# FFN down projection: the last two hidden blocks merged into one Strassen-type product, with their buffers moved to other tags

A Trainium2 kernel in Tile, reviewed for correctness before it was run.

## The reference

~~~python
import math
import jax, jax.numpy as jnp
from jax import lax
import numpy as np
D_MODEL = 1024
BATCH = 1
SEQ = 512
DEPTH = 2
EPS = 1e-6
D_FF = 2816
Q_BLOCK = 128
NUM_BUCKETS = 32
MAX_DISTANCE = 1024
ROPE_THETA = 10000.0
NEG_BIG = -1e30
DIFF_HEADS = 4
DIFF_QK_DIM = 32
DIFF_V_DIM = 64
DIL_HEADS = 6
DIL_HEAD_DIM = 64
DIL_PATTERNS = ((128, 1), (512, 4), (2048, 16))
MLA_HEADS = 6
MLA_Q_RANK = 256
MLA_KV_RANK = 128
MLA_NOPE_DIM = 64
MLA_ROPE_DIM = 32
MLA_V_DIM = 64
DIFF_WIDTH = DIFF_HEADS * DIFF_V_DIM
DIL_WIDTH = DIL_HEADS * DIL_HEAD_DIM
MLA_WIDTH = MLA_HEADS * MLA_V_DIM
MIX_WIDTH = DIFF_WIDTH + DIL_WIDTH + MLA_WIDTH
BIAS_HEADS = DIFF_HEADS + DIL_HEADS
IN_SIZES = (DIFF_HEADS * 2 * DIFF_QK_DIM, DIFF_HEADS * 2 * DIFF_QK_DIM, DIFF_WIDTH,
            DIL_WIDTH, DIL_WIDTH, DIL_WIDTH,
            MLA_Q_RANK, MLA_KV_RANK + MLA_ROPE_DIM)
IN_WIDTH = sum(IN_SIZES)
kernel_name = 'hybrid_parallel_diff_dilated_mla_encoder'
def rms_norm(x, g):
    xf = x.astype(jnp.float32)
    y = xf * lax.rsqrt(jnp.mean(xf * xf, axis=-1, keepdims=True) + EPS)
    return (y * g.astype(jnp.float32)).astype(x.dtype)
def swiglu(x, wg, wu, wd):
    return (jax.nn.silu(x @ wg) * (x @ wu)) @ wd
def t5_bucket(rel):
    half = NUM_BUCKETS // 2
    max_exact = half // 2
    n = jnp.abs(rel)
    nf = jnp.maximum(n, 1).astype(jnp.float32)
    large = max_exact + (jnp.log(nf / max_exact) / math.log(MAX_DISTANCE / max_exact)
                         * (half - max_exact)).astype(jnp.int32)
    large = jnp.minimum(large, half - 1)
    return jnp.where(rel > 0, half, 0) + jnp.where(n < max_exact, n, large)
def rope(x, pos):
    half = x.shape[-1] // 2
    inv = ROPE_THETA ** (-jnp.arange(half, dtype=jnp.float32) / half)
    ang = pos.astype(jnp.float32)[:, None] * inv[None, :]
    cos, sin = jnp.cos(ang), jnp.sin(ang)
    x1, x2 = x[..., :half], x[..., half:]
    return jnp.concatenate([x1 * cos - x2 * sin, x1 * sin + x2 * cos], axis=-1).astype(x.dtype)
def diff_attention(q, k, v, lam, lambda_init, subln_g, bias_table):
    B, H, S, _, dk = q.shape
    dv = v.shape[-1]
    nblk = S // Q_BLOCK
    qb = q.reshape(B, H, nblk, Q_BLOCK, 2, dk).transpose(2, 0, 1, 3, 4, 5)
    kpos = jnp.arange(S)
    scale = dk ** -0.5
    table = bias_table.astype(jnp.float32)
    def block(args):
        qi, start = args
        rel = kpos[None, :] - (start + jnp.arange(Q_BLOCK))[:, None]
        bias = jnp.moveaxis(table[t5_bucket(rel)], -1, 0)
        logits = jnp.einsum('bhqcd,bhkcd->cbhqk', qi, k).astype(jnp.float32) * scale + bias
        p = jax.nn.softmax(logits, axis=-1)
        a = p[0] - lam * p[1]
        return jnp.einsum('bhqk,bhkd->bhqd', a.astype(v.dtype), v)
    starts = jnp.arange(nblk, dtype=jnp.int32) * Q_BLOCK
    out = lax.map(block, (qb, starts))
    out = out.transpose(1, 2, 0, 3, 4).reshape(B, H, S, dv)
    return rms_norm(out, subln_g) * (1.0 - lambda_init)
def dilated_branch(q, k, v, window, dil, bias_table):
    B, H, S, d = q.shape
    R = window // (2 * dil)
    L = S // dil
    nb = -(-L // R)
    Lp = nb * R
    def to_sub(t):
        return t.reshape(B, H, L, dil, d).transpose(0, 1, 3, 2, 4)
    pad_q = ((0, 0), (0, 0), (0, 0), (0, Lp - L), (0, 0))
    pad_kv = ((0, 0), (0, 0), (0, 0), (R, Lp - L + R), (0, 0))
    qb = jnp.pad(to_sub(q), pad_q).reshape(B, H, dil, nb, R, d)
    def bands(t):
        tb = jnp.pad(to_sub(t), pad_kv).reshape(B, H, dil, nb + 2, R, d)
        return jnp.concatenate([tb[:, :, :, :-2], tb[:, :, :, 1:-1], tb[:, :, :, 2:]], axis=4)
    kb, vb = bands(k), bands(v)
    qi = jnp.arange(nb)[:, None] * R + jnp.arange(R)[None, :]
    kj = jnp.arange(nb)[:, None] * R - R + jnp.arange(3 * R)[None, :]
    rel = kj[:, None, :] - qi[:, :, None]
    valid = (jnp.abs(rel) <= R) & (kj[:, None, :] >= 0) & (kj[:, None, :] < L)
    bias = jnp.moveaxis(bias_table.astype(jnp.float32)[t5_bucket(rel * dil)], -1, 0)
    logits = jnp.einsum('bhrnqd,bhrnkd->bhrnqk', qb, kb).astype(jnp.float32) * (d ** -0.5)
    logits = jnp.where(valid, logits + bias[None, :, None], NEG_BIG)
    m = jnp.max(logits, axis=-1, keepdims=True)
    e = jnp.exp(logits - m)
    s = jnp.sum(e, axis=-1, keepdims=True)
    out = jnp.einsum('bhrnqk,bhrnkd->bhrnqd', (e / s).astype(v.dtype), vb)
    lse = (m + jnp.log(s))[..., 0]
    out = out.reshape(B, H, dil, Lp, d)[:, :, :, :L].transpose(0, 1, 3, 2, 4).reshape(B, H, S, d)
    lse = lse.reshape(B, H, dil, Lp)[:, :, :, :L].transpose(0, 1, 3, 2).reshape(B, H, S)
    return out, lse
def dilated_attention(q, k, v, bias_table):
    outs, lses = [], []
    for window, dil in DIL_PATTERNS:
        o, l = dilated_branch(q, k, v, window, dil, bias_table)
        outs.append(o)
        lses.append(l)
    w = jax.nn.softmax(jnp.stack(lses, axis=0), axis=0)
    return jnp.sum(w[..., None] * jnp.stack(outs, axis=0).astype(jnp.float32), axis=0).astype(q.dtype)
def dense_attention(q, k, v):
    B, H, S, dq = q.shape
    nblk = S // Q_BLOCK
    qb = q.reshape(B, H, nblk, Q_BLOCK, dq).transpose(2, 0, 1, 3, 4)
    scale = dq ** -0.5
    def block(qi):
        logits = jnp.einsum('bhqd,bhkd->bhqk', qi, k).astype(jnp.float32) * scale
        p = jax.nn.softmax(logits, axis=-1)
        return jnp.einsum('bhqk,bhkd->bhqd', p.astype(v.dtype), v)
    out = lax.map(block, qb)
    return out.transpose(1, 2, 0, 3, 4).reshape(B, H, S, v.shape[-1])
def mla_mixer(q_down, kv_down, q_norm_g, q_up, kv_norm_g, kv_up, qn_g, kn_g):
    B, S, _ = q_down.shape
    qk_dim = MLA_NOPE_DIM + MLA_ROPE_DIM
    q = (rms_norm(q_down, q_norm_g) @ q_up).reshape(B, S, MLA_HEADS, qk_dim)
    c_kv = rms_norm(kv_down[..., :MLA_KV_RANK], kv_norm_g)
    k_rope = kv_down[..., MLA_KV_RANK:]
    kv = (c_kv @ kv_up).reshape(B, S, MLA_HEADS, MLA_NOPE_DIM + MLA_V_DIM)
    k = jnp.concatenate([kv[..., :MLA_NOPE_DIM],
                         jnp.broadcast_to(k_rope[:, :, None, :], (B, S, MLA_HEADS, MLA_ROPE_DIM))], axis=-1)
    v = kv[..., MLA_NOPE_DIM:].transpose(0, 2, 1, 3)
    q = rms_norm(q, qn_g).transpose(0, 2, 1, 3)
    k = rms_norm(k, kn_g).transpose(0, 2, 1, 3)
    pos = jnp.arange(S)
    q = jnp.concatenate([q[..., :MLA_NOPE_DIM], rope(q[..., MLA_NOPE_DIM:], pos)], axis=-1)
    k = jnp.concatenate([k[..., :MLA_NOPE_DIM], rope(k[..., MLA_NOPE_DIM:], pos)], axis=-1)
    out = dense_attention(q, k, v)
    return out.transpose(0, 2, 1, 3).reshape(B, S, MLA_WIDTH)
def setup_inputs(seed: int = 0) -> dict:
    key = jax.random.key(seed)
    keys = iter(jax.random.split(key, 32))
    L = DEPTH
    def w(shape, fan_in):
        return jax.random.normal(next(keys), shape, jnp.float32) * fan_in ** -0.5
    def g(shape):
        return 1.0 + 0.05 * jax.random.normal(next(keys), shape, jnp.float32)
    return {
        'x': jax.random.normal(next(keys), (BATCH, SEQ, D_MODEL), jnp.float32),
        'rel_bias': 0.5 * jax.random.normal(next(keys), (NUM_BUCKETS, BIAS_HEADS), jnp.float32),
        'ffn1_norm': g((L, D_MODEL)),
        'ffn1_wg': w((L, D_MODEL, D_FF), D_MODEL),
        'ffn1_wu': w((L, D_MODEL, D_FF), D_MODEL),
        'ffn1_wd': w((L, D_FF, D_MODEL), D_FF),
        'mix_norm': g((L, D_MODEL)),
        'w_in': w((L, D_MODEL, IN_WIDTH), D_MODEL),
        'diff_q_norm': g((L, DIFF_QK_DIM)),
        'diff_k_norm': g((L, DIFF_QK_DIM)),
        'diff_lambda': 0.1 * jax.random.normal(next(keys), (L, 4, DIFF_QK_DIM), jnp.float32),
        'diff_subln': g((L, DIFF_V_DIM)),
        'dil_q_norm': g((L, DIL_HEAD_DIM)),
        'dil_k_norm': g((L, DIL_HEAD_DIM)),
        'mla_q_norm': g((L, MLA_Q_RANK)),
        'mla_q_up': w((L, MLA_Q_RANK, MLA_HEADS * (MLA_NOPE_DIM + MLA_ROPE_DIM)), MLA_Q_RANK),
        'mla_kv_norm': g((L, MLA_KV_RANK)),
        'mla_kv_up': w((L, MLA_KV_RANK, MLA_HEADS * (MLA_NOPE_DIM + MLA_V_DIM)), MLA_KV_RANK),
        'mla_qn': g((L, MLA_NOPE_DIM + MLA_ROPE_DIM)),
        'mla_kn': g((L, MLA_NOPE_DIM + MLA_ROPE_DIM)),
        'w_o': w((L, MIX_WIDTH, D_MODEL), MIX_WIDTH),
        'ffn2_norm': g((L, D_MODEL)),
        'ffn2_wg': w((L, D_MODEL, D_FF), D_MODEL),
        'ffn2_wu': w((L, D_MODEL, D_FF), D_MODEL),
        'ffn2_wd': w((L, D_FF, D_MODEL), D_FF),
    }
def reference(x, rel_bias, ffn1_norm, ffn1_wg, ffn1_wu, ffn1_wd, mix_norm, w_in,
              diff_q_norm, diff_k_norm, diff_lambda, diff_subln, dil_q_norm, dil_k_norm,
              mla_q_norm, mla_q_up, mla_kv_norm, mla_kv_up, mla_qn, mla_kn, w_o,
              ffn2_norm, ffn2_wg, ffn2_wu, ffn2_wd):
    B, S, _ = x.shape
    split_points = [int(p) for p in np.cumsum(IN_SIZES)[:-1]]
    diff_bias = rel_bias[:, :DIFF_HEADS]
    dil_bias = rel_bias[:, DIFF_HEADS:]
    for l in range(DEPTH):
        lambda_init = 0.8 - 0.6 * math.exp(-0.3 * (l + 1))
        x = x + 0.5 * swiglu(rms_norm(x, ffn1_norm[l]), ffn1_wg[l], ffn1_wu[l], ffn1_wd[l])
        h = rms_norm(x, mix_norm[l])
        dq, dk, dv, lq, lk, lv, mq, mkv = jnp.split(h @ w_in[l], split_points, axis=-1)
        dq = rms_norm(dq.reshape(B, S, DIFF_HEADS, 2, DIFF_QK_DIM), diff_q_norm[l]).transpose(0, 2, 1, 3, 4)
        dk = rms_norm(dk.reshape(B, S, DIFF_HEADS, 2, DIFF_QK_DIM), diff_k_norm[l]).transpose(0, 2, 1, 3, 4)
        dv = dv.reshape(B, S, DIFF_HEADS, DIFF_V_DIM).transpose(0, 2, 1, 3)
        lp = diff_lambda[l].astype(jnp.float32)
        lam = jnp.exp(jnp.sum(lp[0] * lp[1])) - jnp.exp(jnp.sum(lp[2] * lp[3])) + lambda_init
        out_a = diff_attention(dq, dk, dv, lam, lambda_init, diff_subln[l], diff_bias)
        out_a = out_a.transpose(0, 2, 1, 3).reshape(B, S, DIFF_WIDTH)
        lq = rms_norm(lq.reshape(B, S, DIL_HEADS, DIL_HEAD_DIM), dil_q_norm[l]).transpose(0, 2, 1, 3)
        lk = rms_norm(lk.reshape(B, S, DIL_HEADS, DIL_HEAD_DIM), dil_k_norm[l]).transpose(0, 2, 1, 3)
        lv = lv.reshape(B, S, DIL_HEADS, DIL_HEAD_DIM).transpose(0, 2, 1, 3)
        out_b = dilated_attention(lq, lk, lv, dil_bias).transpose(0, 2, 1, 3).reshape(B, S, DIL_WIDTH)
        out_c = mla_mixer(mq, mkv, mla_q_norm[l], mla_q_up[l], mla_kv_norm[l], mla_kv_up[l], mla_qn[l], mla_kn[l])
        mix = jnp.concatenate([out_a, out_b, out_c], axis=-1)
        x = x + mix @ w_o[l]
        x = x + 0.5 * swiglu(rms_norm(x, ffn2_norm[l]), ffn2_wg[l], ffn2_wu[l], ffn2_wd[l])
    return x
_drawn_inputs = setup_inputs
def setup_inputs(seed=0):
    import zlib
    import numpy as np
    out = dict(_drawn_inputs(seed))
    spreads = {}
    factors = {'diff_q_norm': 2.886,
     'dil_q_norm': 8.0,
     'dil_k_norm': 8.0,
     'mla_q_norm': 8.0,
     'mla_kv_norm': 7.051,
     'mla_qn': 8.0,
     'mla_kn': 8.0}
    for name, (base, spread) in spreads.items():
        noise = np.random.default_rng([zlib.crc32(name.encode()), seed]).standard_normal(out[name].shape)
        drawn = base * np.exp(spread * noise) if base else spread * noise
        out[name] = __import__('jax').numpy.asarray(drawn.astype(out[name].dtype))
    for name, factor in factors.items():
        out[name] = (out[name] * factor).astype(out[name].dtype)
    return out
~~~

## The kernel before

This version passed the check below.

Parts that the change does not touch are left out, as marked.

~~~python
import math
from contextlib import ExitStack
import numpy as np
import concourse.bass as bass
import concourse.tile as tile
from concourse import mybir
from concourse.masks import make_identity
from concourse._compat import with_exitstack
F32 = mybir.dt.float32
F32R = mybir.dt.float32r
AF = mybir.ActivationFunctionType
ALU = mybir.AluOpType
AX = mybir.AxisListType
PSUM = bass.MemoryType.PSUM
DRAM = bass.MemoryType.DRAM
P = 128
D = 1024
S = 512
L = 2
FF = 2816
KD = D // P
NT = S // P
EPS = 1e-6
BIG = 3.0e38
DIFF_H, DIL_H, MLA_H = 4, 6, 6
HEADS = DIFF_H + DIL_H
C_DQ, C_DV, C_LQ, C_LV, C_MQ = 0, 512, 768, 1536, 1920
LAG_T, LAG_AV, PREP = 3, 5, 1
V_END, DIL_LATE, LATENT_END, LATENT_V, VALUES_END, OUT_END = 4, 27, 29, 34, 37, 65
ROOM = 3.5
FF_BLOCKS = (4, 4, 4, 4, 4, 2)
@with_exitstack
def encoder_kernel(ctx: ExitStack, tc, T: dict, out):
    nc = tc.nc
    cp = ctx.enter_context(tc.tile_pool(name="cp", bufs=1))
    wp = ctx.enter_context(tc.tile_pool(name="wp", bufs=1))
    ps = ctx.enter_context(tc.tile_pool(name="ps", bufs=2, space=PSUM))
    dr = ctx.enter_context(tc.tile_pool(name="dr", bufs=1, space=DRAM))
    uid = [0]
    def nm(s):
        uid[0] += 1
        return f"{s}_{uid[0]}"
    def bank(tag):
        return ps.tile([P, 512], F32, tag=tag, bufs=PS_BUFS[tag], name=nm("ps" + tag))
    PS_BUFS = {"A": 2, "B": 2, "C": 1, "D": 2, "E": 1}
    N_XG, N_A, N_RAW, N_W, N_QK, N_T = 16, 6, 10, 4, 8, 5
    Q = 2 * P
    def split(hi, lo, src, scale=None, eng=nc.vector):
        if scale is None:
            nc.scalar.activation(hi, src, AF.Copy)
            eng.tensor_tensor(out=lo, in0=src, in1=hi.bitcast(F32), op=ALU.subtract)
        else:
            nc.scalar.activation(hi, src, AF.Copy, scale=scale)
            nc.vector.scalar_tensor_tensor(
                out=lo, in0=src, scalar=scale, in1=hi.bitcast(F32), op0=ALU.mult, op1=ALU.subtract
            )
    def mm3(o, a, b, start=True, stop=True):
        n = len(a)
        for i in range(n):
            (ah, al), (bh, bl) = a[i], b[i]
            kw = {} if start and stop else {"skip_group_check": True}
            nc.tensor.matmul(o, ah, bh, start=(start and i == 0), stop=False, **kw)
            nc.tensor.matmul(o, ah, bl, start=False, stop=False, **kw)
            nc.tensor.matmul(o, al, bh, start=False, stop=(stop and i == n - 1), **kw)
    ident = cp.tile([P, P], F32, name="ident")
    make_identity(nc, ident)
    nhalf = cp.tile([P, 64], F32, name="nhalf")
    nc.gpsimd.memset(nhalf, -0.5)
# ... lines 69 to 73 left out
    G_COL = {}
# ... lines 75 to 77 left out
    def gain_columns(width, loads, eng):
        rows = cp.tile([P, P], F32, tag="sm", bufs=2, name=nm("grow"))
        nc.gpsimd.memset(rows, 1.0)
        cols = cp.tile([P, width], F32, name=nm("gT"))
# ... lines 82 to 87 left out
        pg = bank("E")
        nc.tensor.transpose(pg[:, :P], rows, ident)
        nc.vector.tensor_copy(cols, pg[:, :width])
    def big_rows(name):
# ... lines 92 to 97 left out
    H = D // 2
    X = [[cp.tile([P, H], F32, name=f"x{t}{d}") for d in range(2)] for t in range(NT)]
# ... lines 100 to 102 left out
    def x_transposed(k, tag):
        px = bank(tag)
        for t in range(NT):
            nc.tensor.transpose(px[:, t * P:(t + 1) * P], X[t][k // 4][:, k % 4 * P:(k % 4 + 1) * P], ident)
        return px
    sq = {}
    def square(t, d, junk):
        if "ssq" not in sq:
            sq["ssq"] = cp.tile([P, 2, NT], F32, tag="ssq", bufs=2, name=nm("ssq"))
        nc.scalar.activation(junk, X[t][d], AF.Square, accum_out=sq["ssq"][:, d, t:t + 1])
    def token_factor():
        ssq = sq.pop("ssq")
        r = cp.tile([P, NT], F32, tag="r", bufs=2, name=nm("r"))
# ... lines 116 to 118 left out
    def wraw(shape, dt=F32, tag="raw"):
        return wp.tile(list(shape), dt, tag=tag, bufs=N_RAW, name=nm(tag))
# ... lines 121 to 124 left out
    def wsplit(src, shape):
        h = wp.tile(list(shape), F32R, tag="whi", bufs=N_W, name=nm("whi"))
        lo = wp.tile(list(shape), F32R, tag="wlo", bufs=N_W, name=nm("wlo"))
# ... lines 128 to 130 left out
    def sums(c, eng=nc.vector):
# ... lines 132 to 136 left out
        eng.tensor_tensor(out=c[:, I_S4, :], in0=c[:, I_A12, :], in1=c[:, I_S2, :], op=ALU.subtract)
    class Seven:
        def __init__(self, ops, load, n, w, q3_first):
            self.ops, self.load, self.w, self.q3_first = ops, load, w, q3_first
            self.parts = [range(h, min(h + 2, n)) for h in range(0, n, 2)]
            self.raw, self.banks, self.opens = {}, {}, False
        def src(self, ij, h):
            return self.load(int(ij[0]) - 1, int(ij[1]) - 1, self.parts[h])
        def fetch(self, keys=("11", "21", "u1", "22", "u3")):
            for key in keys:
                ij, plus = {"u1": ("12", "11"), "u3": ("12", "22")}.get(key, (key, None))
                for h in range(len(self.parts)):
                    t = self.raw[key, h] = wload(self.src(ij, h), [P, len(self.parts[h]), self.w])
                    if plus:
                        nc.gpsimd.dma_start(t, self.src(plus, h), accum_op=ALU.add)
        def add(self, dst, a, b):
            for h in range(len(self.parts)):
                if (dst, h) not in self.raw:
                    self.raw[dst, h] = wraw([P, len(self.parts[h]), self.w])
                nc.vector.tensor_tensor(out=self.raw[dst, h], in0=self.raw[a, h], in1=self.raw[b, h], op=ALU.add)
        def seed(self, tag, t, src):
            o = self.banks[tag, t] = bank(tag)
            if self.opens and tag == "B":
                x = self.ops[0][0]
                nc.tensor.matmul(o, x[:, 0, :P], x[:, 0:2, :], start=True, stop=True)
            nc.scalar.activation(o[:, :self.w], src, AF.Copy, scale=-1.0)
        def multiply(self, i, key, tag, start, stop):
            w = []
            for h, ks in enumerate(self.parts):
                hi, lo = wsplit(self.raw[key, h], [P, len(ks), self.w])
                w += [(hi[:, j, :], lo[:, j, :]) for j in range(len(ks))]
            for t in range(2):
                if start:
                    self.banks[tag, t] = bank(tag)
                tk = slice(t * P, (t + 1) * P)
                mm3(
                    self.banks[tag, t][:, :self.w], [(h[:, i, tk], lo[:, i, tk]) for h, lo in self.ops], w,
                    start, stop,
                )
                yield t, self.banks[tag, t][:, :self.w]
        def run(self, done):
            for t, o in self.multiply(I_A11, "11", "A", True, False):
                self.seed("B", t, o)
            for t, o in self.multiply(I_A12, "21", "A", False, True):
                done("c11", t, o)
            yield
            for t, o in self.multiply(I_S1, "u1", "D", True, False):
                done("q5", t, o)
            self.add("u1", "u1", "22")
            for t, o in self.multiply(I_S2, "u1", "B", False, False):
                done("v", t, o)
            self.add("21", "u1", "21")
            for t, o in self.multiply(I_S3, "u3", "B", False, True):
                self.seed("A", t, o)
                done("w", t, o)
            last = [lambda: self.multiply(I_S4, "22", "D", False, True), lambda: self.multiply(I_A22, "21", "A", False, True)]
            names = ["q53", "c21"]
            for j in (0, 1) if self.q3_first else (1, 0):
                for t, o in last[j]():
                    done(names[j], t, o)
    def ffn(l, pre, fp, halves, last=False, first=False, aside=lambda: None):
        def tmp(shape=(P, 512)):
            return fp.tile(list(shape), F32, tag="t", bufs=N_T, name=nm("t"))
        def eight():
            return fp.tile([P, 8, Q], F32, tag="c8", bufs=2, name=nm("c8"))
        def operand(tag, bufs):
            return tuple(fp.tile([P, 7, Q], F32R, tag=tag, bufs=bufs, name=nm(tag)) for _ in range(2))
        def split7(op, c):
            h, lo = op
            nc.scalar.activation(h, c[:, :7, :], AF.Copy)
            nc.vector.tensor_tensor(out=lo, in0=c[:, :7, :], in1=h.bitcast(F32), op=ALU.subtract)
        wg = T[pre + "_wg"][l].rearrange("(k p) c -> p k c", p=P)
        wu = T[pre + "_wu"][l].rearrange("(k p) c -> p k c", p=P)
        wd = T[pre + "_wd"][l].rearrange("(j p) c -> p j c", p=P)
        def gate_up(m0, n):
            def load(i, j, ks):
                k = 4 * halves[ks[0] // 2] + 2 * i
                return (wg, wu)[j][:, k:k + 2, m0 * P:(m0 + n) * P]
            return Seven(xa, load, 4, n * P, False)
        def down(m0, n):
            def load(i, j, ks):
                return wd[:, m0 + i * n // 2 + ks[0]:m0 + i * n // 2 + ks[-1] + 1, j * H:(j + 1) * H]
            return Seven([operand("h7", 4) for _ in range(n // 2)], load, n // 2, H, True)
        def gate_up_done(w, hid):
            s = {}
            def silu(t, o):
                s["g", t] = tmp()
                nc.scalar.activation(s["g", t][:, :w], o, AF.Silu, scale=r[:, t:t + 1])
            def gated(t):
                y = hid[:, t, :w]
                nc.vector.scalar_tensor_tensor(
                    out=y, in0=y, scalar=r[:, t:t + 1], in1=s["g", t][:, :w], op0=ALU.mult, op1=ALU.mult
                )
            def done(what, t, o):
                u = 2 + t
                if what == "c11":
                    silu(t, o)
                elif what == "q5":
                    s["q5", t] = o
                elif what == "v":
                    nc.scalar.activation(hid[:, t, :w], o, AF.Copy)
                elif what == "w":
                    y = hid[:, u, :w]
                    nc.scalar.activation(y, o, AF.Copy)
                    nc.vector.tensor_tensor(out=y, in0=s["q5", t], in1=y, op=ALU.add)
                elif what == "q53":
                    y = hid[:, t, :w]
                    nc.vector.tensor_tensor(out=y, in0=o, in1=y, op=ALU.add)
                    gated(t)
                elif what == "c21":
                    silu(u, o)
                    gated(u)
            return done
        def down_done(final):
            def plus(t, d, o, end=True):
                x = X[t][d]
                nc.vector.scalar_tensor_tensor(out=x, in0=o, scalar=0.5, in1=x, op0=ALU.mult, op1=ALU.add)
                if final and end and not last:
                    square(t, d, tmp())
            def done(what, t, o):
                u = 2 + t
                if what == "c11":
                    plus(t, 0, o)
                elif what in ("q5", "w"):
                    plus(u, 1, o, what == "w")
                elif what in ("v", "q53"):
                    plus(t, 1, o, what == "q53")
                elif what == "c21":
                    plus(u, 0, o)
            return done
        def hidden_operand(dn, hid, n):
            for k in range(n // 2):
                c = eight()
                for i in range(2):
                    j = k + i * n // 2
                    pt = bank("CE"[i])
                    for t in range(NT):
                        nc.tensor.transpose(pt[:, t * P:(t + 1) * P], hid[:, t, j * P:(j + 1) * P], ident)
                    dst = c[:, I_A11:I_A21 + 1:I_A21, :] if i == 0 else c[:, I_A12:I_A22 + 1:I_A22 - I_A12, :]
                    nc.scalar.activation(dst, pt.rearrange("p (a q) -> p a q", a=2), AF.Copy)
                sums(c)
                split7(dn.ops[k], c)
        blocks, m0 = [], 0
        for n in FF_BLOCKS:
            blocks.append((m0, n))
            m0 += n
        downs = {0: down(*blocks[0])}
        xa = [operand("x7", 8) for _ in range(4)]
        ups = [gate_up(*b) for b in blocks]
        if first:
            load_x(0)
            ups[0].fetch(("11",))
            load_x(1)
            ups[0].fetch(("21", "u1", "22", "u3"))
        for j in range(4):
            h, lo = xa[j]
            ks = [4 * halves[j // 2] + 2 * i + j % 2 for i in range(2)]
            pts = [x_transposed(ks[i], "CDDEBBCD"[2 * j + i]) for i in range(2)]
            c = eight()
            for i in range(2):
                g = gcol(pre + "_norm", l, ks[i])
                split(h[:, i, :], lo[:, i, :], pts[i][:, :Q], g)
                dst = c[:, I_A11:I_A21 + 1:I_A21, :] if i == 0 else c[:, I_A12:I_A22 + 1:I_A22 - I_A12, :]
                nc.scalar.activation(dst, pts[i].rearrange("p (a q) -> p a q", a=2), AF.Copy, scale=g)
            sums(c)
            nc.scalar.activation(h[:, 2:, :], c[:, 2:7, :], AF.Copy)
            nc.vector.tensor_tensor(out=lo[:, 2:, :], in0=c[:, 2:7, :], in1=h[:, 2:, :].bitcast(F32), op=ALU.subtract)
        if first:
            for d in range(2):
                for t in range(NT):
                    square(t, d, tmp())
        r = token_factor()
        ups[0].opens = True
        def turn(i):
            hidden_operand(downs[i], hids[i], blocks[i][1])
        hids = {}
        nb = len(blocks)
        def run_up(i, between):
            if i == 2:
                aside()
            if not (first and i == 0):
                ups[i].fetch()
            hids[i] = fp.tile([P, NT, 512], F32, tag="c8", bufs=2, name=nm("hid"))
            w = blocks[i][1] * P
            for _ in ups[i].run(gate_up_done(w, hids[i])):
                between()
        def run_down(i, between=lambda: None):
            downs[i].fetch()
            for _ in downs[i].run(down_done(i == nb - 1)):
                between()
        def start_down(i):
            if i not in downs:
                downs[i] = down(*blocks[i])
            turn(i)
        run_up(0, lambda: None)
        for i in range(1, nb):
            run_up(i, lambda: start_down(i - 1))
            run_down(i - 1, (lambda: start_down(i)) if i == nb - 1 else (lambda: None))
        run_down(nb - 1)
        if last:
            for d in range(2):
                for t in range(NT):
                    nc.sync.dma_start(out[0, t * P:(t + 1) * P, d * H:(d + 1) * H], X[t][d])
    drep, ropeC, ropeS = [], {}, {}
    nlam = cp.tile([P, L], F32, name="nlam")
    subg = cp.tile([P, L, 64], F32, name="subg")
    def setup():
        gain_columns(38, [big_rows(n) for n in big[1:]], nc.gpsimd)
        gain_columns(12, [
            (n, L, [(slice(j * w, (j + 1) * w), T[n][:, 0:w]) for j in range(rep)]) for n, rep, w in rep_gains
        ], nc.gpsimd)
        for name, sc in (("diff_q_norm", 32 ** -0.5), ("dil_q_norm", 64 ** -0.5), ("mla_qn", 96 ** -0.5)):
            cols, a, _ = G_COL[name]
            nc.vector.tensor_scalar(cols[:, a:a + L], cols[:, a:a + L], sc, None, op0=ALU.mult)
        rb33 = cp.tile([33, HEADS], F32, name="rb33")
        nc.vector.memset(rb33, 0.0)
        nc.vector.memset(rb33[32:33, DIFF_H:HEADS], 1.0)
        nc.gpsimd.dma_start(rb33[0:32, :], T["rel_bias"])
        oh = wp.tile([33, 1024], F32, tag="raw", bufs=N_RAW, name="oh")
        nc.gpsimd.dma_start(oh, T["c_onehot"])
        vec = wp.tile([HEADS, 1024], F32, tag="raw", bufs=N_RAW, name="vec")
        for j in range(2):
            pv = bank("C")
            nc.tensor.matmul(pv[:HEADS, :], rb33, oh[:, j * 512:(j + 1) * 512], start=True, stop=True)
            nc.vector.tensor_copy(vec[:, j * 512:(j + 1) * 512], pv[:HEADS, :])
        dvec = dr.tile([HEADS, 1024], F32, name="dvec")
        nc.gpsimd.dma_start(dvec, vec)
        drep.extend(dr.tile([P, 1024], F32, name=f"drep{h}") for h in range(HEADS))
        for h in range(HEADS):
            nc.gpsimd.dma_start(drep[h], dvec[h:h + 1, :].to_broadcast([P, 1024]))
        lamb = cp.tile([P, L, 4, 32], F32, tag="sm", bufs=2, name="lamb")
        nc.gpsimd.dma_start(lamb, T["diff_lambda"][None, :, :, :].to_broadcast([P, L, 4, 32]))
        lpr = cp.tile([P, L, 2, 32], F32, tag="sm", bufs=2, name="lpr")
        nc.vector.tensor_tensor(out=lpr, in0=lamb[:, :, 0::2, :], in1=lamb[:, :, 1::2, :], op=ALU.mult)
        ldot = cp.tile([P, L, 2], F32, name="ldot")
        nc.vector.tensor_reduce(out=ldot, in_=lpr, axis=AX.X, op=ALU.add)
        lexp = cp.tile([P, L, 2], F32, name="lexp")
        nc.scalar.activation(lexp, ldot, AF.Exp)
        nc.vector.tensor_tensor(out=nlam, in0=lexp[:, :, 1], in1=lexp[:, :, 0], op=ALU.subtract)
        nc.gpsimd.dma_start(subg, T["diff_subln"][None, :, :].to_broadcast([P, L, 64]))
        for l in range(L):
            li = 0.8 - 0.6 * math.exp(-0.3 * (l + 1))
            nc.vector.tensor_scalar(nlam[:, l:l + 1], nlam[:, l:l + 1], -li, None, op0=ALU.add)
            nc.vector.tensor_scalar(subg[:, l, :], subg[:, l, :], 1.0 - li, None, op0=ALU.mult)
        cs = cp.tile([P, NT, 2, 16], F32, tag="sm", bufs=2, name="cs")
        nc.gpsimd.dma_start(cs, T["c_rope"].rearrange("(t p) a c -> p t a c", p=P))
        for nme in ("mla_qn", "mla_kn"):
            gr = cp.tile([P, L, 32], F32, tag="sm", bufs=2, name=nm("gr"))
            nc.gpsimd.dma_start(gr, T[nme][None, :, 64:96].to_broadcast([P, L, 32]))
            for l in range(L):
                c_ = cp.tile([P, NT, 2, 16], F32, name=nm("rc"))
                s_ = cp.tile([P, NT, 2, 16], F32, name=nm("rs"))
                for a in range(2):
                    g_ = gr[:, l, None, a * 16:(a + 1) * 16].to_broadcast([P, NT, 16])
                    nc.vector.tensor_tensor(out=c_[:, :, a, :], in0=cs[:, :, 0, :], in1=g_, op=ALU.mult)
                    g_ = gr[:, l, None, (1 - a) * 16:(2 - a) * 16].to_broadcast([P, NT, 16])
                    nc.vector.tensor_tensor(out=s_[:, :, a, :], in0=cs[:, :, 1, :], in1=g_, op=ALU.mult)
                nc.vector.tensor_scalar(s_[:, :, 0, :], s_[:, :, 0, :], -1.0, None, op0=ALU.mult)
                ropeC[nme, l], ropeS[nme, l] = c_, s_
    def mixer(l, sb):
        def t2k(tag, bufs, dt=F32, shape=(P, 512)):
            return sb.tile(list(shape), dt, tag=tag, bufs=bufs, name=nm(tag))
        def small(tag, shape, bufs=3):
            return sb.tile(list(shape), F32, tag=tag, bufs=bufs, name=nm(tag))
        def toeplitz(h):
            b = sb.tile([P, 896], F32, tag="toe", bufs=2, name=nm("toe"))
            nc.scalar.dma_start(b, bass.AP(drep[h].tensor, drep[h].offset + 127, [[1023, P], [1, 896]]))
            return b
        xg = {}
        ks = [*range(KD // 2, KD), *range(KD // 2)]
        for i, k in enumerate(ks):
            px = x_transposed(k, "ABCDABDE"[i])
            hl = tuple(t2k("xg", N_XG, F32R) for _ in range(2))
# ... lines 410 to 414 left out
        def to(dst):
            return lambda t, src, sc: nc.scalar.activation(dst(t), src, AF.Copy, scale=sc)
        def to_values(v, h0, n):
            def put(t, src, sc):
# ... lines 419 to 421 left out
        def project(c0, n, put, tags="AA"):
            wl_ = {}
            def load():
                cs = c0 if isinstance(c0, tuple) else (c0,)
                w = n // len(cs)
                most = 4 if n <= 256 else 3
                for a in (4, 0) if most == 4 else range(0, KD, most):
                    m = min(most, KD - a)
                    raw = wraw([P, m, n])
# ... lines 431 to 434 left out
            def piece(t):
                if t == 0:
                    load()
                pp = bank(tags[t % 2])
                tk = slice(t * P, (t + 1) * P)
                mm3(pp[:, :n], [(xg[k][0][:, tk], xg[k][1][:, tk]) for k in ks], [wl_[k] for k in ks])
                put(t, pp[:, :n], r[:, t:t + 1])
            fs = [lambda t=t: piece(t) for t in range(NT)]
            cost.update((f, 0.0101 * n) for f in fs)
            return fs
        def group_ssq(z, a0, ng, w, rs):
            def piece(t):
                s_ = sb.tile([P, ng, w], F32, tag="zsq", bufs=1, name=nm("zsq"))
# ... lines 448 to 453 left out
        def head_pow(rs, h):
            c = rs[:, :, h:h + 1]
            nc.gpsimd.tensor_tensor(out=c, in0=c, in1=nhalf[:, :NT, None], op=ALU.pow)
            return c
        def transpose4(zsel, rows, tag="C"):
            pt = bank(tag)
            for t in range(NT):
                nc.tensor.transpose(pt[:rows, t * P:(t + 1) * P], zsel(t), ident)
            return pt
        mixT = []
        def close_pair(src, eng=nc.vector):
# ... lines 465 to 468 left out
        def norm_heads(z, g, w, rsg, rep):
            zn = sb.tile([P, NT, rep, w], F32, tag="zn", bufs=2, name=nm("zn"))
# ... lines 471 to 476 left out
        class Head:
            bias = None
            maps = 1
            toe = None
        zd = [wraw([P, NT, 256]) for _ in range(2)]
        rsd = [small("rsd", [P, NT, 8], 2) for _ in range(2)]
        vd = wraw([P, NT, 256])
        def diff_qk(g):
            fs = project((P * g, 256 + P * g), 256, to(lambda t: zd[g][:, t, :]), "AA" if g else "AB")
            fs += group_ssq(zd[g], 0, 8, 32, rsd[g])
            return fs + [lambda: flat_mean(rsd[g], 32)]
# ... lines 488 to 491 left out
        def pair_of(key, h, shape):
            if h % 2 == 0:
                o_cur[key] = sb.tile(shape, F32, tag="o", bufs=3, name=nm("o"))
            return o_cur[key]
        def diff_head(h):
# ... lines 497 to 500 left out
            def prep(c, j):
# ... lines 502 to 508 left out
                zn = norm_heads(zd[g], i, 32, rsd[g][:, :, i:i + 1], 3)
                pt = transpose4(lambda t: zn[:, t].rearrange("p a b -> p (a b)"), 96)
                qt = t2k("qk", N_QK, F32R)
                gc = gcol(gname, l)
                nc.scalar.activation(qt[:96], pt[:96], AF.Copy, scale=gc[:96])
                b0 = 64 if j == 0 else 32
                sl = slice(b0, b0 + 32)
                nc.vector.scalar_tensor_tensor(
                    out=qt[sl], in0=pt[sl], scalar=gc[sl], in1=qt[sl].bitcast(F32),
                    op0=ALU.mult, op1=ALU.subtract,
                )
                qk[c, j] = qt
            hd.prep = [lambda c=c, j=j: prep(c, j) for c in range(2) for j in range(2)]
            def score(c, t, pS):
                nc.tensor.matmul(pS, qk[c, 0][:96, t * P:(t + 1) * P], qk[c, 1][:96, :], start=True, stop=True)
            hd.score = score
            hd.v = lambda kt: vd[:, kt, h * 64:(h + 1) * 64]
            def done(av):
                o = pair_of("d", h, [P, NT, P])
                inv = small("invd", [P, NT])
                nc.vector.reciprocal(inv, hd.sums[0])
                inv = inv[:, :, None].to_broadcast([P, NT, 64])
                av = av[:, :256].rearrange("p (t d) -> p t d", t=NT)
                w = small("dw", [P, NT, 64], 1)
# ... lines 533 to 537 left out
                rstd(rr, rr, 64, NT)
                nc.vector.tensor_tensor(out=w, in0=w, in1=rr[:, :, None].to_broadcast([P, NT, 64]), op=ALU.mult)
                nc.vector.tensor_tensor(
                    out=o[:, :, (h % 2) * 64:(h % 2) * 64 + 64], in0=w,
                    in1=subg[:, l, None, :].to_broadcast([P, NT, 64]), op=ALU.mult,
                )
                if h % 2 == 1:
# ... lines 545 to 548 left out
        vl = sb.tile([P, NT, DIL_H, 2, 64], F32R, tag="v2", bufs=1, name=nm("vl"))
# ... lines 550 to 555 left out
        def summed_out(key, h):
            def done(av):
                o = pair_of(key, h, [P, S])
                a = (h % 2) * 64
                nc.scalar.activation(o[a:a + 64], av[64:128], AF.Copy)
                nc.vector.tensor_tensor(out=o[a:a + 64], in0=av[0:64], in1=o[a:a + 64], op=ALU.add)
                if h % 2 == 1:
                    late.append(lambda: close_pair(o, nc.vector if key == "m" and h == MLA_H - 1 else nc.gpsimd))
            return done
        def dil_head(h):
# ... lines 566 to 568 left out
            def prep(j):
                zn = norm_heads(zl[h // 2], j * 2 + h % 2, 64, head_pow(rsl[h // 2], j * 2 + h % 2), 2)
                pt = transpose4(lambda t: zn[:, t].rearrange("p a b -> p (a b)"), P, "CA"[j])
                gc = gcol(("dil_q_norm", "dil_k_norm")[j], l)
                hi = t2k("qk", N_QK, F32R)
                if j == 0:
                    nc.scalar.activation(hi, pt, AF.Copy, scale=gc)
                    nc.vector.scalar_tensor_tensor(
                        out=hi[64:], in0=pt[64:], scalar=gc[64:], in1=hi[64:].bitcast(F32),
                        op0=ALU.mult, op1=ALU.subtract,
                    )
                    qk[0] = hi
                else:
                    lo = t2k("qk", N_QK, F32R)
                    split(hi, lo, pt, gc)
                    qk[1], qk[2] = hi, lo
            hd.prep = [lambda j=j: prep(j) for j in range(2)]
            def score(c, t, pS):
                q = qk[0][:, t * P:(t + 1) * P]
                nc.tensor.matmul(pS, q, qk[1], start=True, stop=False)
                nc.tensor.matmul(pS, q, qk[2], start=False, stop=True)
            hd.score = score
            hd.v = lambda kt: vl[:, kt, h].rearrange("p a d -> p (a d)")
            hd.done = summed_out("l", h)
            return hd
        zm = sb.tile([P, NT, 416], F32, tag="zm", bufs=1, name=nm("zm"))
        def seam(t, src, sc):
            to_values(vl, 4, 2)(t, src[:, :P], sc)
            nc.scalar.activation(zm[:, t, :P], src[:, P:], AF.Copy, scale=sc)
        fill = project(C_LV + 256, 256, seam)
        fill += project(C_MQ + P, 288, to(lambda t: zm[:, t, P:]))
# ... lines 600 to 602 left out
        def lat_stats():
            for t in range(NT):
                for i, (a, b) in enumerate(((0, 256), (256, 384), (384, 416))):
                    s_ = sb.tile([P, 256], F32, tag="zsq", bufs=1, name=nm("zsq"))
# ... lines 607 to 611 left out
        def lat_operand(j):
            pt = transpose4(lambda t: zm[:, t, j * P:(j + 1) * P], P)
            hi = t2k("xg", N_XG, F32R)
            lo = t2k("xg", N_XG, F32R)
            split(hi, lo, pt, gcol("mla_q_norm", l, j) if j < 2 else gcol("mla_kv_norm", l))
            lat.append((hi, lo))
        fill.append(lat_stats)
# ... lines 619 to 621 left out
        zq = sb.tile([P, NT, MLA_H, 96], F32, tag="zq", bufs=1, name=nm("zq"))
# ... lines 623 to 627 left out
        def q_up(j, t):
# ... lines 629 to 636 left out
            nc.scalar.activation(
                zq[:, t, 3 * j:3 * j + 3, :].rearrange("p a b -> p (a b)"), pp[:, :288], AF.Copy,
                scale=rqc[:, 0, t:t + 1],
            )
# ... lines 641 to 650 left out
        def k_up(t):
            pp, sc = latent_up(t, 0)
            for j in range(2):
                nc.scalar.activation(
                    zk[j][:, t].rearrange("p h c -> p (h c)"), pp[:, 192 * j:192 * (j + 1)], AF.Copy, scale=sc
                )
        def v_up(t):
# ... lines 658 to 662 left out
        def k_ssq():
            for t in range(NT):
                s_ = sb.tile([P, MLA_H, 64], F32, tag="zsq", bufs=1, name=nm("zsq"))
# ... lines 666 to 668 left out
            nc.vector.tensor_tensor(
                out=rk, in0=rk, in1=st[:, 2, :][:, :, None].to_broadcast([P, NT, MLA_H]), op=ALU.add
            )
            flat_mean(rk, 96)
# ... lines 673 to 685 left out
        def rotary_q(j):
            z = zq[:, :, 3 * j:3 * j + 3, :]
            c_, s_ = ropeC["mla_qn", l], ropeS["mla_qn", l]
            rot = sb.tile([P, NT, 3, 32], F32, tag="toe", bufs=2, name=nm("rot"))
            for a in range(2):
                nc.vector.tensor_tensor(
                    out=rot[:, :, :, 16 * a:16 * a + 16], in0=z[:, :, :, 80 - 16 * a:96 - 16 * a],
                    in1=s_[:, :, None, a, :].to_broadcast([P, NT, 3, 16]), op=ALU.mult,
                )
            for a in range(2):
                qs = z[:, :, :, 64 + 16 * a:80 + 16 * a]
                nc.vector.tensor_tensor(
                    out=qs, in0=qs, in1=c_[:, :, None, a, :].to_broadcast([P, NT, 3, 16]), op=ALU.mult
                )
            nc.vector.tensor_tensor(out=z[:, :, :, 64:96], in0=z[:, :, :, 64:96], in1=rot, op=ALU.add)
# ... lines 701 to 711 left out
        def mla_head(h):
            hd = Head()
            qk = {}
            def prep(j):
                zn = sb.tile([P, NT, 96], F32, tag="zn", bufs=2, name=nm("zn"))
                rh = head_pow(rk, h) if j else head_pow(rq[h // 3], h % 3)
                if j == 0:
                    nc.gpsimd.tensor_tensor(
                        out=zn, in0=zq[:, :, h, :], in1=rh.to_broadcast([P, NT, 96]),
                        op=ALU.mult,
                    )
                else:
                    nc.gpsimd.tensor_tensor(
                        out=zn[:, :, 0:64], in0=zk[h // 3][:, :, h % 3, :],
# ... lines 726 to 729 left out
                    )
                pt = transpose4(lambda t: zn[:, t, :], 96, "CA"[j])
                hi = t2k("qk", N_QK, F32R)
                lo = t2k("qk", N_QK, F32R)
                split(hi[:96], lo[:96], pt[:96], gcol(("mla_qn", "mla_kn")[j], l)[:96])
                qk[j] = (hi, lo)
            hd.prep = [lambda j=j: prep(j) for j in range(2)]
# ... lines 737 to 749 left out
        def stage_score(u):
            hd, t = u
            if t == 0:
                hd.sums = [small(f"sum{c}", [P, NT], 4) for c in range(hd.maps)]
                if hd.bias is not None:
                    hd.toe = toeplitz(hd.bias)
            es = []
            for c in range(hd.maps):
# ... lines 758 to 761 left out
                acc = hd.sums[c][:, t:t + 1]
                if hd.toe is not None:
                    nc.vector.tensor_tensor_reduce(
                        out=e, in0=pS, in1=hd.toe[:, 384 - P * t:896 - P * t], op0=ALU.add, op1=ALU.min,
                        scale=-1.0, scalar=BIG, accum_out=mx,
                    )
                    nc.scalar.activation(e, e, AF.Exp, bias=mx, scale=-1.0, accum_out=acc)
                else:
                    nc.vector.tensor_reduce(out=mx, in_=pS, axis=AX.X, op=ALU.max, negate=True)
                    nc.scalar.activation(e, pS, AF.Exp, bias=mx, accum_out=acc)
                es.append(e)
            if hd.maps == 2:
# ... lines 774 to 779 left out
                )
            else:
                inv = small("inv", [P, 1], 8)
                nc.vector.reciprocal(inv, hd.sums[0][:, t:t + 1])
                nc.gpsimd.tensor_tensor(out=es[0], in0=es[0], in1=inv.to_broadcast([P, S]), op=ALU.mult)
            exps[id(hd), t] = es[0]
        def stage_transpose(u):
# ... lines 787 to 789 left out
            for kt in range(NT):
                nc.tensor.transpose(pT[:, kt * P:(kt + 1) * P], e[:, kt * P:(kt + 1) * P], ident)
            if hd.maps == 2:
                pt = ptd[:, t, :]
                nc.scalar.activation(pt, pT, AF.Copy)
                pts[id(hd), t] = pt
                return
            if t % 2 == 0:
                pts[id(hd), t // 2] = tuple(
                    wp.tile([P, 2, S], F32R, tag=tag, bufs=N_W, name=nm("pt")) for tag in ("whi", "wlo")
# ... lines 800 to 802 left out
        def stage_av(u):
# ... lines 804 to 806 left out
            if hd.maps == 2:
                pt = pts.pop((id(hd), t))
                for kt in range(NT):
                    nc.tensor.matmul(
                        hd.av[:, t * 64:(t + 1) * 64], pt[:, kt * P:(kt + 1) * P], hd.v(kt),
                        start=(kt == 0), stop=(kt == NT - 1),
                    )
            elif t % 2 == 1:
                o = hd.av[:, (t - 1) * P:(t + 1) * P]
                parts = [x.rearrange("p t (k q) -> p t k q", k=NT) for x in pts.pop((id(hd), t // 2))]
                for i, x in enumerate(parts):
                    for kt in range(NT):
# ... lines 819 to 882 left out
    for l in range(L):
        with tc.tile_pool(name=f"f{l}", bufs=1, reuse_waits="tile") as fp:
# ... lines 885 to 888 left out
        with tc.tile_pool(name=f"m{l}", bufs=1, reuse_waits="tile") as mp:
            mixer(l, mp)
        with tc.tile_pool(name=f"g{l}", bufs=1, reuse_waits="tile") as fp:
# ... lines 892 to 908 left out
_INS = ['x', 'rel_bias', 'ffn1_norm', 'ffn1_wg', 'ffn1_wu', 'ffn1_wd', 'mix_norm', 'w_in',
# ... lines 910 to 912 left out
_OUTS = [((1, S, D), 'float32')]
def kernel(**inputs):
# ... lines 915 to 919 left out
    for name, a in given:
        arrays[f"in_{name}_dram"] = a
        args[name] = nc.dram_tensor(
            f"in_{name}_dram", a.shape, mybir.dt.from_np(a.dtype), kind="ExternalInput"
        ).ap()
    outs = [
        nc.dram_tensor(f"out_{i}_dram", shape, mybir.dt.from_np(np.dtype(dt)), kind="ExternalOutput").ap()
# ... lines 927 to 934 left out
~~~

## The change

The feed-forward part splits the hidden width into blocks of 4, 4, 4, 4, 4 and 2 chunks and ran one seven-product down projection per block. The change runs the last two blocks, 4 and 2 chunks, as one down projection over three operand pairs, which saves a pass of seeds, PSUM evacuations and residual updates. The merged operand takes the `x7` slots that the gate/up input no longer needs, and the narrow last hidden block moves to two tiles of the `t` tag so that one `c8` slot stays free for the transposes.

~~~diff
--- before.py
+++ after.py
@@ -212,19 +212,23 @@
             def load(i, j, ks):
                 k = 4 * halves[ks[0] // 2] + 2 * i
                 return (wg, wu)[j][:, k:k + 2, m0 * P:(m0 + n) * P]
             return Seven(xa, load, 4, n * P, False)
-        def down(m0, n):
+        def down(bs, tag, bufs):
+            firsts = [(m0 + k, n // 2) for m0, n in bs for k in range(n // 2)]
             def load(i, j, ks):
-                return wd[:, m0 + i * n // 2 + ks[0]:m0 + i * n // 2 + ks[-1] + 1, j * H:(j + 1) * H]
-            return Seven([operand("h7", 4) for _ in range(n // 2)], load, n // 2, H, True)
-        def gate_up_done(w, hid):
+                m, step = firsts[ks[0]]
+                return wd[:, m + i * step:m + i * step + len(ks), j * H:(j + 1) * H]
+            return Seven([operand(tag, bufs) for _ in firsts], load, len(firsts), H, True)
+        def gate_up_done(w, hid_):
             s = {}
+            def hid(t):
+                return hid_(t)[:, :w]
             def silu(t, o):
                 s["g", t] = tmp()
                 nc.scalar.activation(s["g", t][:, :w], o, AF.Silu, scale=r[:, t:t + 1])
             def gated(t):
-                y = hid[:, t, :w]
+                y = hid(t)
                 nc.vector.scalar_tensor_tensor(
                     out=y, in0=y, scalar=r[:, t:t + 1], in1=s["g", t][:, :w], op0=ALU.mult, op1=ALU.mult
                 )
             def done(what, t, o):
@@ -233,15 +237,15 @@
                     silu(t, o)
                 elif what == "q5":
                     s["q5", t] = o
                 elif what == "v":
-                    nc.scalar.activation(hid[:, t, :w], o, AF.Copy)
+                    nc.scalar.activation(hid(t), o, AF.Copy)
                 elif what == "w":
-                    y = hid[:, u, :w]
+                    y = hid(u)
                     nc.scalar.activation(y, o, AF.Copy)
                     nc.vector.tensor_tensor(out=y, in0=s["q5", t], in1=y, op=ALU.add)
                 elif what == "q53":
-                    y = hid[:, t, :w]
+                    y = hid(t)
                     nc.vector.tensor_tensor(out=y, in0=o, in1=y, op=ALU.add)
                     gated(t)
                 elif what == "c21":
                     silu(u, o)
@@ -263,25 +267,25 @@
                     plus(t, 1, o, what == "q53")
                 elif what == "c21":
                     plus(u, 0, o)
             return done
-        def hidden_operand(dn, hid, n):
+        def hidden_operand(ops, hid, n):
             for k in range(n // 2):
                 c = eight()
                 for i in range(2):
                     j = k + i * n // 2
                     pt = bank("CE"[i])
                     for t in range(NT):
-                        nc.tensor.transpose(pt[:, t * P:(t + 1) * P], hid[:, t, j * P:(j + 1) * P], ident)
+                        nc.tensor.transpose(pt[:, t * P:(t + 1) * P], hid(t)[:, j * P:(j + 1) * P], ident)
                     dst = c[:, I_A11:I_A21 + 1:I_A21, :] if i == 0 else c[:, I_A12:I_A22 + 1:I_A22 - I_A12, :]
                     nc.scalar.activation(dst, pt.rearrange("p (a q) -> p a q", a=2), AF.Copy)
                 sums(c)
-                split7(dn.ops[k], c)
+                split7(ops[k], c)
         blocks, m0 = [], 0
         for n in FF_BLOCKS:
             blocks.append((m0, n))
             m0 += n
-        downs = {0: down(*blocks[0])}
+        downs = {0: down(blocks[:1], "h7", 4)}
         xa = [operand("x7", 8) for _ in range(4)]
         ups = [gate_up(*b) for b in blocks]
         if first:
             load_x(0)
@@ -306,34 +310,45 @@
                 for t in range(NT):
                     square(t, d, tmp())
         r = token_factor()
         ups[0].opens = True
-        def turn(i):
-            hidden_operand(downs[i], hids[i], blocks[i][1])
         hids = {}
         nb = len(blocks)
-        def run_up(i, between):
+        def run_up(i, between=lambda: None):
             if i == 2:
                 aside()
             if not (first and i == 0):
                 ups[i].fetch()
-            hids[i] = fp.tile([P, NT, 512], F32, tag="c8", bufs=2, name=nm("hid"))
             w = blocks[i][1] * P
+            if w > 256:
+                hid = fp.tile([P, NT, 512], F32, tag="c8", bufs=2, name=nm("hid"))
+                hids[i] = lambda t: hid[:, t, :]
+            else:
+                parts = [fp.tile([P, 2, 256], F32, tag="t", bufs=N_T, name=nm("hid")) for _ in range(2)]
+                hids[i] = lambda t: parts[t // 2][:, t % 2, :]
             for _ in ups[i].run(gate_up_done(w, hids[i])):
                 between()
-        def run_down(i, between=lambda: None):
-            downs[i].fetch()
-            for _ in downs[i].run(down_done(i == nb - 1)):
+        def run_down(dn, final=False, between=lambda: None):
+            dn.fetch()
+            for _ in dn.run(down_done(final)):
                 between()
-        def start_down(i):
+        def turn(i):
             if i not in downs:
-                downs[i] = down(*blocks[i])
-            turn(i)
-        run_up(0, lambda: None)
-        for i in range(1, nb):
-            run_up(i, lambda: start_down(i - 1))
-            run_down(i - 1, (lambda: start_down(i)) if i == nb - 1 else (lambda: None))
-        run_down(nb - 1)
+                downs[i] = down(blocks[i:i + 1], "h7", 4)
+            hidden_operand(downs[i].ops, hids[i], blocks[i][1])
+        def turn_last():
+            downs[nb - 2] = down(blocks[nb - 2:], "x7", 8)
+            n = blocks[nb - 2][1]
+            hidden_operand(downs[nb - 2].ops[:n // 2], hids[nb - 2], n)
+            hidden_operand(downs[nb - 2].ops[n // 2:], hids[nb - 1], blocks[nb - 1][1])
+        run_up(0)
+        for i in range(1, nb - 1):
+            run_up(i, lambda: turn(i - 1))
+            if i < nb - 2:
+                run_down(downs[i - 1])
+        run_up(nb - 1)
+        run_down(downs[nb - 3], between=turn_last)
+        run_down(downs[nb - 2], final=True)
         if last:
             for d in range(2):
                 for t in range(NT):
                     nc.sync.dma_start(out[0, t * P:(t + 1) * P, d * H:(d + 1) * H], X[t][d])
~~~

## The check

The check is the build for the chip, then a run in the instruction-level simulator with its race detector on. The run must end, and the outputs must be finite and agree with the reference within bounds. The ways it can end:

A. it passes
B. a data race: two accesses to the same memory (SBUF, PSUM or DRAM) that nothing orders, a PSUM bank conflict among them
C. a semaphore race: a wait that different increments can meet, or an increment or clear that is not ordered with a wait and can change what the wait sees
D. deadlock or hang: instructions wait on each other for ever, whether the build finds the cycle, the simulator stops, or the run times out
E. NaN or inf turns up in an output or on the way
F. wrong values: finite, but they differ from the reference by more than the check allows
G. a read of memory that was never written or still holds another tile's data, or an access out of bounds
H. the build refuses the kernel: no space, an operand or instruction that the hardware rules do not allow, or a check of the builder such as low-precision accumulation
I. the chip stops the program with an error

## The review, before the run

**Coverage and indices.** `nb` is 6. The loop runs ups 1 to 4 with `turn(0)` to `turn(3)` and runs downs 0, 1 and 2 (`if i < nb - 2`). Up 5, down 3 and the merged down 4 follow, so every block is consumed once.

For the merged down, `firsts` is [(16,2), (17,2), (20,1)] and `parts` is [0..1] and [2]. `load` reads chunks 16–17 or 18–19 for part 0, and 20 or 21 for part 1.

`hidden_operand` pairs `j = k + i * n // 2`, which gives (16,18), (17,19) and (20,21). These match `ops[:2]` and `ops[2:]`. `multiply` builds three weight entries for three ops, so `mm3` indexes agree.

**Closures.** `hid` and `parts` are locals of each `run_up` call, so the lambdas in `hids` do not alias. `lambda: turn(i - 1)` is called inside its own iteration. `run()` yields once, so `turn_last` runs once, before `downs[nb - 2]` is looked up for the final call.

**`x7` reuse.** All eight slots hold `xa`, which every up reads. `turn_last` is traced after `run_up(nb - 1)` has finished, so the six new tiles wait only for earlier matmuls. The seed that reads `self.ops[0][0]` happens only in `ups[0]`.

**`h7`.** Four slots hold `downs[3]` across up 5, and nothing else writes the tag in that time.

**`c8`, two slots.** During `turn_last`, `hids[4]` holds one slot and one `eight()` the other. A later `eight()` waits for `split7` of an earlier one. That wait can reach back to the end of up 5 through `x7`, but up 5 writes no `c8` tile and uses no C or E bank. No cycle closes.

**`t`, five slots: the tightest count, and the place deserving least trust.** In up 5, `silu(0)` and `silu(1)` hold two tiles until `q53`. The two hidden `parts` take two more at "v" and "w". With `q3_first` False, `c21` comes next: `silu(2)` takes the fifth slot and `gated(2)` frees it before `silu(3)` asks. The peak is exactly 5 and it fits. `gated(2)` needs only earlier work. The `square` scratch tiles of the final down come after the transposes that release `parts`.

**`raw` and `whi`/`wlo`.** The merged down fetches 5 keys × 2 parts, which is 10 tiles in 10 slots. `add` writes in place over "u1" and "21". Each multiply takes two tiles of `whi` and two of `wlo`, out of 4 each. The four-chunk ups already have this footprint.

**PSUM written-bits.** Up 5 is 256 columns wide, so its `start=True` groups in A and D clear the whole bank's bits and set only half, by the zero-region rule in the Trainium skill's page "PSUM — Partial Sum Buffer". Down 3 begins its own A and D groups with `start=True` over 512 columns before any seed in A is added to. The B banks were opened over 512 columns in `ups[0]` and have no later `start=True` in this FFN, so their bits stay set. An up of width 256 followed by downs of 512 also occurred before the change.

**PSUM slots.** `turn_last` uses only C and E, inside a down, as `start_down` did before.

**Shapes and space.** `parts` tiles of [P,2,256] and `tmp` tiles of [P,512] are both 2 KiB per partition. The `x7` and `c8` shapes are unchanged, so no pool grows. `hid(t)[:, :w]` gives 256 columns for the narrow block, and both halves are written before the transposes read them.

**Residual and statistics.** Every down still adds to all eight `X` halves. `final=True` only on the last down gives each `ssq` column one square, taken after the last addition to that half.

**Numerics.** The merged product accumulates three pairs in fp32 PSUM instead of two plus one. The change in rounding is negligible.

Chances: A 91%, B 1%, C 0.5%, D 3%, E 0.5%, F 2%, G 0.5%, H 1%, I 0.5%.

Forecast: A

## The result

The version passed the check. It also gave the right result on a Trainium2 chip.

## Why

The version passed the check and was right on a chip. No run with a part left out is shown, so the reasons below come from the code, and every "would have" is not run.

**The merged weights.** `firsts` is [(16, 2), (17, 2), (20, 1)] for the last two blocks. `Seven` cuts three positions into `[0, 1]` and `[2]`, and `load` takes only `m, step = firsts[ks[0]]` for a whole part. This is right because no part straddles two blocks: positions 0 and 1 both lie in the four-chunk block, start at neighbouring chunks and have the same step. With the last two blocks in the order 2, 4, the first part would have mixed steps 1 and 2 and read wrong rows of `wd`, giving finite wrong values.

**Operand against weights.** `hidden_operand` pairs chunks `j = k + i * n // 2`, counted from the start of the block, which over the whole hidden width are (16, 18), (17, 19) and (20, 21). `load` returns the same chunks for i = 0 and 1. The slices `ops[:n // 2]` and `ops[n // 2:]` keep the order of `firsts`.

**The `c8` slots.** Two slots serve `hid` and `eight()`. `turn_last` needs `hids[4]` alive after up 5, and it needs an `eight()` as well. With two slots and this order of the code, the narrow `hids[5]` therefore had to leave the tag, which `if w > 256:` does.

Had it stayed, both slots would have been held when `turn_last` began. In code order, the waiter is the first copy into `eight()` for block 4. Later in the code come the k = 1 transposes of `hids[4]`, which would release its slot. The first of those transposes need the one buffer of bank "C", which is freed only by the waiting copy. The copy would wait for the slot of `hids[4]`, the slot for the transposes, and the transposes for the copy. The slot of `hids[5]` would be no way out, since its transposes come later still and begin on the same bank.

**The `t` slots.** In up 5 the first writes on `t` run as follows: `silu(0)`, `silu(1)`, `parts[0]` at "v", `parts[1]` at "w", then `silu(2)` at "c21". That is five of `N_T` = 5. `gated(2)` precedes `silu(3)` in the code, reads only finished tiles and frees one slot. With four slots, only `gated(0)` and `gated(1)` at the later "q53" could have freed one for `silu(2)`. Whether the scheduler could have moved them forward is not settled.

**The `x7` slots.** `xa` fills all eight until the last matmuls of up 5. `turn_last` creates and writes the six new tiles during down 3, after `run_up(nb - 1)` in the code, so its waits for these slots point only backwards. Called at the yield inside up 5, it would have asked for slots ahead of the matmuls that free them, and it would have placed its read of `hids[5]` before anything of it was written.

**The order of downs.** `if i < nb - 2` skips the down at i = 4, and `run_down(downs[nb - 3], between=turn_last)` runs it after up 5. `run` yields once, so `turn_last` runs once, and `downs[nb - 2]` exists before the final call looks it up.

**PSUM.** Each product opens A and D with `start=True` at its own width before it adds to them. The B banks were opened over 512 columns by the matmul in `seed` during `ups[0]`. Down 4, at 512 columns, therefore adds only where bits are set.

**Statistics.** `final=True` is given to one down only. Where `last` is False, `plus` squares each half of `X` after its last addition, so each `ssq` column is filled once; where it is True, `plus` squares nothing.

The result does not show how close any count came to failing, nor whether the change saves time.

## On a chip

On the chip PSUM keeps its data and written-bits from earlier kernels of the same runtime process, as the Trainium skill's page "PSUM — Partial Sum Buffer" states, while the simulator starts unwritten memory at NaN. The feed-forward code opens the banks it accumulates in with `start=True` before adding to them, and the run on a Trainium2 chip gave the right result. Nothing shown says how many chip runs were made.

## The review in hindsight

The review forecast A and was right. The step that decided it was the count on the tag it trusted least: "The peak is exactly 5 and it fits." It followed `q3_first` to find that "c21" comes before "q53", which is the order that makes the count tight, and found `gated(2)` standing between `silu(2)` and `silu(3)`.

The other deciding step was the `c8` walk. It noted that a wait can reach back through `x7` to up 5, and closed it with "up 5 writes no `c8` tile and uses no C or E bank."

There are two small gaps. It checked `load` by listing chunks, which is correct for these block sizes, but did not name the condition that makes it so: a part must not straddle two blocks. It also did not say that leaving the narrow block in `c8` would have closed a cycle.

## What to carry to other kernels

When work is deferred past another stage, list every tile that now lives longer and recount each tag's slots in first-write order, scratch tiles included. When a tag is reused for a second purpose, check that the new writer stands in the code after the last reader of the old tiles. When blocks of different sizes are merged under one loader, check that no single load spans two blocks, even when their strides are equal, since their chunks need not be neighbours.
